# A change to a kernel

A Trainium2 kernel in raw Bass for eight cores. Each change is traced through the code before it is run; then its result is given, and at the end why.

## The inputs

From the reference program:

~~~python
D_MODEL = 1024
BATCH = 1
SEQ = 16384
DEPTH = 1
HEAD_DIM = 64
ATT_GROUPS = ((128, 1), (512, 4), (2048, 16))
HEADS_PER_GROUP = 4
N_ATT_HEADS = HEADS_PER_GROUP * len(ATT_GROUPS)
ATT_WIDTH = N_ATT_HEADS * HEAD_DIM
ATT_MERGED = HEADS_PER_GROUP * HEAD_DIM
BLK = 128
POOL_WINDOWS = (2, 4, 8, 16)
POOL_GROUP_WIDTH = 3 * D_MODEL // 16
POOL_WIDTH = POOL_GROUP_WIDTH * len(POOL_WINDOWS)
D_FF = 4 * D_MODEL
N_IN = 3 * ATT_WIDTH + POOL_WIDTH + 2 * D_MODEL
NORM_EPS = 1e-6
ALIBI_MAX_BIAS = 8.0
def setup_inputs(seed: int = 0) -> dict:
    key = jax.random.key(seed)
    ks = jax.random.split(key, 12)
    f32 = jnp.float32
    def nrm(k, shape, fan_in):
        return jax.random.normal(k, shape, f32) * (fan_in ** -0.5)
    def gain(k, shape):
        return 1.0 + 0.02 * jax.random.normal(k, shape, f32)
    return {
        "x": jax.random.normal(ks[0], (BATCH, SEQ, D_MODEL), f32),
        "norm_mix_g": gain(ks[1], (DEPTH, D_MODEL)),
        "w_in": nrm(ks[2], (DEPTH, D_MODEL, N_IN), D_MODEL),
        "w_att_out": nrm(ks[3], (DEPTH, ATT_MERGED, D_MODEL), ATT_MERGED),
        "w_pool_grp": nrm(ks[4], (DEPTH, len(POOL_WINDOWS), POOL_GROUP_WIDTH, POOL_GROUP_WIDTH),
                          POOL_GROUP_WIDTH),
        "pool_scale": 1.0 + 0.1 * jax.random.normal(ks[5], (DEPTH, POOL_WIDTH), f32),
        "w_pool_out": nrm(ks[6], (DEPTH, POOL_WIDTH, D_MODEL), POOL_WIDTH),
        "w_out": nrm(ks[7], (DEPTH, D_MODEL, D_MODEL), D_MODEL),
        "norm_mlp_g": gain(ks[8], (DEPTH, D_MODEL)),
        "w_mlp_in": nrm(ks[9], (DEPTH, D_MODEL, D_FF), D_MODEL),
        "w_mlp_out": nrm(ks[10], (DEPTH, D_FF, D_MODEL), D_FF),
        "norm_final_g": gain(ks[11], (D_MODEL,)),
    }
~~~

## The kernel

This version passes the check below. Parts that the changes do not touch are left out, as marked.

~~~python
from contextlib import ExitStack
import numpy as np
import concourse.bass as bass
import concourse.mybir as mybir
from concourse.bass_utils import run_bass_kernel_spmd
F32 = mybir.dt.float32
BF16 = mybir.dt.bfloat16
ALU = mybir.AluOpType
AF = mybir.ActivationFunctionType
NCORES = 8
TOK = 2048
KB = 1024
# ... lines 13 to 23 stand in the diff
AHEAD_SQ = 4
ALLB = (0, 1, 2, 3, 4, 5, 6, 7)
# ... lines 26 to 33 stand in the diff
    def __init__(self):
        self.fills = [0] * 8
        self.turn = {}
        self.at = {}
        self.by = {}
    def take(self, key, pool, by):
        i = self.turn.get(pool, 0)
        self.turn[pool] = i + 1
        b = pool[i % len(pool)]
        self.fills[b] += 1
        self.at[key] = (b, self.fills[b])
        self.by[key] = by
def blocks(gi):
# ... lines 47 to 53 stand in the diff
STAT_OF = {i: n for n, (lo, hi) in enumerate(X_STATS) for i in range(lo, hi)}
def chain_shape(key):
    kind = key[0]
    if kind in ("k", "q"):
        return 8, 512
    if kind == "tr":
# ... lines 60 to 71 left out
CH_PARTS = ([(0, 0, 0, 128)], [(0, 128, 0, 64), (1, 0, 64, 64)], [(1, 64, 0, 128)],
            [(2, 0, 0, 128)], [(2, 128, 0, 64), (3, 0, 64, 64)], [(3, 64, 0, 128)])
def maps(gi):
# ... lines 75 to 92 stand in the diff
        n = first + int((i - lo + 1) * step) - at
        out += [("tr", i)] + chains[at:at + 1] + [("hk", i)] + chains[at + 1:at + n]
# ... lines 95 to 124 stand in the diff
    d, nb = DIL[gi], blocks(gi)
    def part(r, j):
        lo, hi = max(j, 1), min(j + 1, nb)
        return r, j, lo, hi - lo + 1
# ... lines 129 to 136 left out
    if gi == 1:
        return [(2 * u + 1, [2 * u, 2 * u + 1]) for u in range(8)]
    return [(9 * p + 2 * q + 2, [9 * p + 2 * q + i for i in range(3)]) for p in range(2) for q in range(4)]
# ... lines 140 to 147 stand in the diff
        if (rr, jj) == (r, j):
            return o, lo
        o += 128 * n
    return None
def columns(gi, tile):
    return 128 * sum(n for _, _, _, n in TILES[gi][tile][1])
# ... lines 154 to 157 left out
    for key in BESIDE[gi]:
        n, w = chain_shape(key)
        at = 0
# ... lines 161 to 169 left out
def units_in(gi, slot):
    return [u for u, (last, _) in enumerate(UNITS[gi]) if last + LAG == slot]
def ended_in(gi, slot):
    return [key for key, _, end in PIECES[gi][slot] if end == chain_shape(key)[0]]
def out_tiles(gi, u):
    return [("pv", gi, u, 0)] if gi == 2 else [("pv", gi, u, hh) for hh in range(2)]
def plan_banks():
# ... lines 177 to 188 stand in the diff
                        by = "dve"
                    elif key[0] == "hk":
# ... lines 191 to 201 stand in the diff
                B.take((what, j, T), ALLB, "act" if what in ("ga", "gp") else "dve")
    for s in range(16):
        for half in range(2):
            B.take(("wo", s, half), ALLB, "dve")
# ... lines 206 to 219 left out
def build():
# ... lines 221 to 234 left out
    pscale_d = dram("pscale", [96, 8])
# ... lines 236 to 242 left out
    with es:
        arena = es.enter_context(nc.sbuf_tensor("arena", [128, ARENA_KB * 256], F32))
        psf = [es.enter_context(nc.psum_tensor("psf%d" % i, [128, 512], F32)) for i in range(8)]
        def V(off_kb, nbytes, dt=F32, pat=None, **kw):
            off = int(off_kb * KB)
            assert off % 4 == 0 and nbytes % 4 == 0 and off + nbytes <= ARENA_KB * KB, (off, nbytes)
            a = arena[:, off // 4:(off + nbytes) // 4]
            if dt == BF16:
                a = a.bitcast(BF16)
            if pat:
                a = a.rearrange(pat, **kw)
            return a
# ... lines 255 to 258 left out
        pscale = small[:, 8:16]
        ss, rs, rstd = small[:, 16:53], small[:, 53:90], small[:, 90:127]
        ss2, ms2, r2 = small[:, 128:144], small[:, 144:160], small[:, 160:176]
        ss3, rs3, rstd3 = small[:, 176:192], small[:, 192:208], small[:, 208:224]
        uThl = V(53.25, 2 * KB, BF16, "p (k t) -> p k t", k=8)
# ... lines 264 to 302 stand in the diff
        H_AT = [176, 180, 189, 193, 197, 201] + list(range(56, 96, 4))
        hbuf = [V(o, 4 * KB) for o in H_AT]
        gmlp_b, gfin_b = V(136, 4 * KB), V(140, 4 * KB)
        hb = [V(128 + 2 * i, 2 * KB, BF16) for i in range(3)]
        junk_c = V(134, 2 * KB, BF16)
# ... lines 308 to 315 left out
        w_att_v = w_att.rearrange("(k p) n -> p k n", p=128)
# ... lines 317 to 321 left out
        B = plan_banks()
        at, by = B.at, B.by
        def sem(name):
            return es.enter_context(nc.semaphore(name))
        ps_full = [sem("ps_full%d" % i) for i in range(8)]
        ps_done = [sem("ps_done%d" % i) for i in range(8)]
        x_in = [sem("x_in%d" % i) for i in range(NX)]
        xh_in = [sem("xh_in%d" % i) for i in range(NXH)]
        h_in = [sem("h_in%d" % i) for i in range(16)]
        w_ready = [sem("w_ready%d" % i) for i in range(NSLOT)]
        d_ready = [[sem("d%d_ready%d" % (what + 1, i)) for i in range(3)] for what in range(2)]
        ident_in, hone_in, gmix_in, pscale_in = sem("ident_in"), sem("hone_in"), sem("gmix_in"), sem("pscale_in")
        btab_in = {gi: sem("btab_in%d" % gi) for gi in (2, 1, 0)}
        ptab_in, grp_in, wat_in, wo_in = sem("ptab_in"), sem("grp_in"), sem("wat_in"), sem("wo_in")
# ... lines 336 to 342 stand in the diff
        def loaded(e, name):
            i = W_ORDER.index(name)
            e.wait_ge(w_ready[i % NSLOT], 16 * (i // NSLOT + 1))
        def d_loaded(e, fg, what):
            e.wait_ge(d_ready[what][fg % 3], 16 * (fg // 3 + 1))
        def full(e, key):
            b, n = at[key]
            e.wait_ge(ps_full[b], n)
            return psf[b]
        def emptied(e, keys):
            last = {}
            for key in keys:
                b, n = at[key]
                last[b] = max(n, last.get(b, 0))
            for b, n in sorted(last.items()):
                e.wait_ge(ps_done[b], n)
        def claim(e, key):
            b, n = at[key]
            if n > 1:
                e.wait_ge(ps_done[b], n - 1)
# ... lines 363 to 370 left out
        def x_loaded(e, i):
            if i <= 16:
                e.wait_ge(x_in[i % NX], 16 * (i // NX + 1))
            else:
                e.wait_ge(xh_in[(i - 17) % NXH], 16 * ((i - 17) // NXH + 1))
        def key_tokens(gi, n):
            d = DIL[gi]
            t0 = (n // d - 1) * 128 * d + n % d
# ... lines 379 to 404 left out
        def pe_program(pe):
# ... lines 406 to 409 left out
            def chain(key, first, end):
# ... lines 411 to 414 left out
                ps = claim(pe, key) if first == 0 else psf[at[key][0]]
# ... lines 416 to 444 left out
                elif kind == "pz":
                    _, cb, b0, _ = key
# ... lines 447 to 459 left out
                elif kind == "wc":
# ... lines 461 to 463 left out
                    for i in range(first, end):
                        g, c0, row, rows = CH_PARTS[m][i // 2]
# ... lines 466 to 470 left out
                else:
                    _, ch, q0 = key
                    cb = ch // 2
# ... lines 474 to 476 left out
                    for i in range(first, end):
                        q, part = divmod(i, len(CH_PARTS[ch]))
                        bl = 1 + q0 * 4 + q
                        g, _, row, rows = CH_PARTS[ch][part]
# ... lines 481 to 494 left out
                    inst.then_inc(ps_full[at[key][0]], 1)
            pe.wait_ge(ident_in, 16)
            for key in INPUT:
# ... lines 498 to 504 stand in the diff
                    o = (r * blocks(gi) + m - 1) * 128
                    return slice(o, o + 128 * n)
                def product(key, h, tile, r, j, m, o, n, start, stop):
                    c, lo = part_at(gi, tile, r, j)
                    c += 128 * (m - lo)
# ... lines 510 to 512 left out
                for slot in range(SLOTS[gi]):
                    if slot < len(TILES[gi]):
                        p, parts = TILES[gi][slot]
                        made(made_of(gi, slot))
                        ps = [claim(pe, ("s", gi, slot, hh)) for hh in range(2)]
                        o = 0
                        for i, (r, j, m, n) in enumerate(parts):
                            for hh in range(2):
                                rows = slice(64 * hh, 64 * hh + 64)
# ... lines 522 to 525 left out
                            o += 128 * n
                    for key, first, end in PIECES[gi][slot]:
                        chain(key, first, end)
# ... lines 529 to 537 stand in the diff
                        if gi == 2:
                            m, p = divmod(u, 2)
                            for hh in range(2):
# ... lines 541 to 558 left out
            pe.wait_ge(wat_in, 16)
            for j in range(8):
                jp = j // 2
# ... lines 562 to 566 left out
                for T in range(4):
# ... lines 568 to 570 left out
                    if j == 0 and T == 0:
                        pe.wait_ge(at_done, 16)
# ... lines 573 to 610 left out
        def targets(key):
# ... lines 612 to 631 left out
            if kind == "v":
                _, gi, n0, n1 = key
                b0 = v_block(gi, n0 % DIL[gi], n0 // DIL[gi])
                dst = Vb[gi][:, b0:b0 + n1 - n0, :].rearrange("p b (c x) -> p (b c) x", c=2)
                dst = dst.rearrange("p b (a n) -> p b a n", n=64)[:, :, 0:3:2, :]
                return [(dst, lambda ps: ps[:, :].rearrange("p (b a n) -> p b a n", a=2, n=64))]
            if kind == "pz":
                _, cb, b0, b1 = key
# ... lines 640 to 644 left out
            if kind == "pool":
                _, ch, q0 = key
                return [(pooled[:, ch, q0 * 512:(q0 + 1) * 512], w512)]
            if kind == "tr":
# ... lines 649 to 667 stand in the diff
                if key[0] == "gt":
                    act.wait_ge(pscale_in, 16)
                    for i in range(4):
                        g, kc = 2 * key[1] + i // 2, i % 2
                        inst = act.activation(out=grpT[0:96, g, kc, :], in_=ps[:, :].bitcast(BF16)[0:96, i * 192:(i + 1) * 192],
                                              func=AF.Copy, scale=pscale[0:96, 2 * g + kc:2 * g + kc + 1])
                else:
                    for dst, cut in targets(key):
                        if key[0] == "q":
                            inst = act.activation(out=dst, in_=cut(ps), func=AF.Copy, scale=0.125)
                        else:
                            inst = act.activation(out=dst, in_=cut(ps), func=AF.Copy)
                inst.then_inc(ps_done[at[key][0]], 1)
            def square(i):
# ... lines 682 to 688 stand in the diff
                    if i == 0:
                        act.wait_ge(eps_set, 1)
                    act.wait_ge(squared, i + 1)
                    act.activation(out=rs[:, lo:hi], in_=ss[:, lo:hi], func=AF.Ln, scale=1.0 / 1024.0, bias=eps_c).then_inc(logged, 1)
                    act.wait_ge(logged, n + 1)
                    act.activation(out=rstd[:, lo:hi], in_=rs[:, lo:hi], func=AF.Exp, scale=-0.5).then_inc(rstd_done, 1)
            for i in range(AHEAD_SQ):
                square(i)
            for key in INPUT:
                if key[0] == "tr":
                    if key[1] + AHEAD_SQ < 17:
# ... lines 700 to 731 stand in the diff
                    for key in ended_in(gi, slot):
                        if by[key] == "act":
                            chain_out(key)
                        if key[0] == "tr" and key[1] + 2 < 37:
                            square(key[1] + 2)
# ... lines 737 to 748 stand in the diff
                    j2, T2 = divmod(it - 2, 4)
                    emptied(act, [("at", j2, T2), ("po", j2, T2)])
                for i, what in enumerate(("ga", "gp")):
                    key = (what, j, T)
                    act.activation(out=sg[it % 2][i], in_=w512(full(act, key)), func=AF.Sigmoid).then_inc(ps_done[at[key][0]], 1)
            def turned_out(s):
                key = ("mtr", s)
                act.activation(out=mT[:, 0:8, s * 128:(s + 1) * 128],
                               in_=full(act, key)[:, :].bitcast(BF16)[:, 0:1024].rearrange("p (c t) -> p c t", c=8),
                               func=AF.Copy).then_inc(ps_done[at[key][0]], 1)
            for s in range(16):
# ... lines 760 to 764 left out
                act.activation(out=junk_c, in_=hbuf[s], func=AF.Square, accum_out=ss2[:, s:s + 1]).then_inc(squared2, 1)
            turned_out(14)
            turned_out(15)
            no = 0
            for fg in range(NFG):
                for a in range(4):
                    for b in range(4):
                        key = ("hid", fg, b, a) if fg == 0 else ("hid", fg, a, b)
                        ps = full(act, key)
                        if no >= 2:
                            emptied(act, [hid_order[no - 2]])
                        act.activation(out=rtmp[no % 2], in_=w512(ps), func=AF.Relu).then_inc(relu_done, 1)
                        no += 1
            for s in range(16):
# ... lines 779 to 783 left out
                act.activation(out=junk_c, in_=hbuf[s], func=AF.Square, accum_out=ss3[:, s:s + 1]).then_inc(squared3, 1)
# ... lines 785 to 788 left out
        def dve_program(dve):
            def chain_out(key):
                ps = full(dve, key)
                if key[0] == "gt":
                    dve.wait_ge(pscale_in, 16)
# ... lines 794 to 805 left out
                inst.then_inc(ps_done[at[key][0]], 1)
            def normed(i):
# ... lines 808 to 814 left out
                dve.scalar_tensor_tensor(out=xn(i), in0=xs(i), scalar=rstd[:, i:i + 1], in1=gmix_b,
                                         op0=ALU.mult, op1=ALU.mult).then_inc(xn_done, 1)
# ... lines 817 to 819 left out
                normed(i)
            for key in INPUT:
                if by[key] == "dve":
# ... lines 823 to 850 stand in the diff
                    for key in ended_in(gi, slot):
                        if by[key] == "dve":
                            chain_out(key)
# ... lines 854 to 872 stand in the diff
                s = sg[it % 2]
                if it >= 2:
                    dve.wait_ge(merged_done, it - 1)
                for i, (gate, what) in enumerate((("ga", "at"), ("gp", "po"))):
                    key = (what, j, T)
                    emptied(dve, [(gate, j, T)])
                    dve.tensor_tensor(out=s[2 + i], in0=w512(full(dve, key)), in1=s[i], op=ALU.mult).then_inc(ps_done[at[key][0]], 1)
                emptied(dve, [("at", j, T), ("po", j, T)])
                dve.tensor_tensor(out=mergedT[:, j, T * 512:(T + 1) * 512], in0=s[2], in1=s[3], op=ALU.add).then_inc(merged_done, 1)
            dve.wait_ge(gmlp_in, 16)
            for s in range(16):
                dve.wait_ge(h_in[s], 16)
                for half in range(2):
                    key = ("wo", s, half)
                    hs = slice(half * 512, (half + 1) * 512)
                    dve.tensor_tensor(out=hbuf[s][:, hs], in0=w512(full(dve, key)), in1=hbuf[s][:, hs],
                                      op=ALU.add).then_inc(ps_done[at[key][0]], 1)
# ... lines 890 to 892 left out
                dve.tensor_tensor(out=hb[s % 3], in0=hbuf[s], in1=gmlp_b, op=ALU.mult).then_inc(hb_done, 1)
            dve.wait_ge(squared2, 16)
            dve.tensor_scalar(out=ms2, in0=ss2, scalar1=1.0 / 1024.0, scalar2=1e-6, op0=ALU.mult, op1=ALU.add).then_inc(ms_done, 1)
            dve.wait_ge(ms_done, 1)
            dve.reciprocal(out=r2, in_=ms2).then_inc(r2_done, 1)
            no = 0
            for fg in range(-1, NFG):
                if fg + 1 < NFG:
                    for a in range(4):
                        for b in range(4):
                            fc, T = (b, a) if fg == -1 else (a, b)
                            key = ("hid", fg + 1, fc, T)
                            ps = full(dve, key)
                            dve.wait_ge(relu_done, no + 1)
                            dve.scalar_tensor_tensor(out=hidT[(fg + 1) % 2][:, fc, T * 512:(T + 1) * 512], in0=w512(ps), scalar=0.0,
                                                     in1=rtmp[no % 2], op0=ALU.max, op1=ALU.mult).then_inc(ps_done[at[key][0]], 1)
                            no += 1
                if 0 <= fg and fg != NFG - 2:
                    if fg == 0:
                        dve.wait_ge(r2_done, 1)
                    for s in range(16):
                        for half in range(2):
# ... lines 915 to 917 left out
                            emptied(dve, [before])
                            dve.scalar_tensor_tensor(out=hbuf[s][:, hs], in0=w512(full(dve, key)), scalar=r2[:, s:s + 1],
                                                     in1=hbuf[s][:, hs], op0=ALU.mult, op1=ALU.add).then_inc(ps_done[at[key][0]], 1)
# ... lines 921 to 932 stand in the diff
            dve.wait_ge(rooted3, s + 1)
            dve.reciprocal(out=rstd3[:, s:s + 1], in_=rs3[:, s:s + 1]).then_inc(inverted3, 1)
            dve.wait_ge(inverted3, s + 1)
            dve.scalar_tensor_tensor(out=hbuf[s], in0=hbuf[s], scalar=rstd3[:, s:s + 1], in1=gfin_b,
                                     op0=ALU.mult, op1=ALU.mult).then_inc(scaled, 1)
        def pool_program(pool):
            one2 = float(np.frombuffer(np.uint32(0x3F803F80).tobytes(), dtype=np.float32)[0])
            def weights(i):
                name = W_ORDER[i]
                if i >= NSLOT:
                    full(pool, W_LAST[W_ORDER[i - NSLOT]])
                if name[:2] == "po":
                    g = int(name[2])
                    pool.dma_start(out=w_at[name][0:96], in_=w_po_v[:, g]).then_inc(w_ready[i % NSLOT], 16)
                    return
                if name[:2] == "pz":
                    col = 2304 + 256 * int(name[2])
                elif name[0] == "g":
                    col = (3072 if name[:2] == "ga" else 4096) + 256 * int(name[2])
                else:
# ... lines 953 to 996 stand in the diff
                w1, w2 = w_d(fg)
                if fg == 0:
                    full(pool, ("gp", 5, 3))
                    full(pool, ("ga", 5, 3))
                elif fg < 3:
# ... lines 1002 to 1014 left out
        def sp_program(sp):
            def load_x(i):
                if i <= 16:
                    if i >= NX:
                        sp.wait_ge(xn_done, i - NX + 1)
                    arrived = x_in[i % NX]
                else:
                    if i >= 17 + NXH:
                        sp.wait_ge(xn_done, i - NXH + 1)
                    arrived = xh_in[(i - 17) % NXH]
                gi, r = X_TILES[i]
                if gi == "main":
                    rows = slice(2048 + r * 128, 2048 + (r + 1) * 128)
                else:
                    rows = slice(2048 - 128 * DIL[gi] + r, 2048, DIL[gi])
                sp.dma_start(out=xs(i), in_=xh[rows, :]).then_inc(arrived, 16)
            def load_btab(gi):
                sp.dma_start(out=btab[gi], in_=btab_d[:, gi * 1024:(gi + 1) * 1024].rearrange("p (h q) -> p h q", h=4)
                             ).then_inc(btab_in[gi], 16)
# ... lines 1034 to 1054 stand in the diff
            sp.dma_start(out=gmlp_b, in_=gmlp_d).then_inc(gmlp_in, 16)
            sp.dma_start(out=gfin_b, in_=gfin_d).then_inc(gfin_in, 16)
            for T in range(4):
                full(sp, ("po", 7, T))
            sp.wait_ge(merged_done, 32)
            for s in range(6, 16):
                sp.dma_start(out=hbuf[s], in_=xh[2048 + s * 128:2048 + (s + 1) * 128, :]).then_inc(h_in[s], 16)
            for s in range(16):
                sp.wait_ge(scaled, s + 1)
                sp.dma_start(out=y[s * 128:(s + 1) * 128, :], in_=hbuf[s]).then_inc(y_out, 16)
            sp.wait_ge(y_out, 16 * 16)
# ... lines 1066 to 1136 left out
~~~

## The check

Each version is built for the chip and then run in the instruction-level simulator with its race detector on. The run must end, and the outputs must be finite and agree with the reference within bounds. A version can fail by a data race, a semaphore race, a deadlock, NaN or inf, wrong values, a read of memory that it has not written, or a refusal by the build. The simulator fills memory that was never written with NaN and refuses most reads of bytes that still belong to an earlier tile.

## Change 1, to the kernel above

~~~diff
--- before.py
+++ after.py
@@ -13,11 +13,11 @@
 ARENA_KB = 207
 NEG = -30000.0
 DIL = (1, 4, 16)
+ORDER = (0, 2, 1)
 NFG = 8
 NX, NXH = 6, 2
 NXN, NXNH = 4, 2
 NUH = 2
-NST = 2
 NPT = 8
 LAG = 1
 AHEAD_STT = 3
@@ -26,8 +26,8 @@
 DENSEB = (5, 6, 7)
 SB = (0, 1, 2)
 PVB = (3, 4)
-W_ORDER = (["k0", "q0", "v0", "k1", "v1", "q1", "k2", "v2", "q2", "pz0", "pz1", "pz2"]
-           + ["po%d" % g for g in range(4)] + [w + str(jp) for jp in range(4) for w in ("ga", "gp")])
+W_ORDER = (["k0", "q0", "v0", "k2", "v2", "q2", "k1", "v1", "q1", "pz0"]
+           + ["po%d" % g for g in range(4)] + ["pz1", "pz2"] + [w + str(jp) for jp in range(4) for w in ("ga", "gp")])
 W_COL = {"q": 0, "k": 768, "v": 1536}
 NSLOT = 5
 class Banks:
@@ -47,7 +47,7 @@
     return 16 // DIL[gi]
 def v_pairs(gi, lo, hi):
     return [("v", gi, n, min(n + 2, hi)) for n in range(lo, hi, 2)]
-X_TILES = [("main", s) for s in range(16)] + [(gi, r) for gi in (0, 1, 2) for r in range(DIL[gi])]
+X_TILES = [("main", s) for s in range(16)] + [(gi, r) for gi in ORDER for r in range(DIL[gi])]
 N_MAIN = 16
 HALO = {t: i for i, t in enumerate(X_TILES)}
 X_STATS = [(0, 1), (1, 2), (2, 3), (3, 4)] + [(i, i + 2) for i in range(4, 16, 2)] + [(i, i + 1) for i in range(16, 37)]
@@ -75,18 +75,21 @@
     return ([("k", gi, c, T) for T in range(4) for c in range(2)] + v_pairs(gi, DIL[gi], 16 + DIL[gi])
             + [("q", gi, c, T) for c in range(2) for T in range(4)])
 def input_order():
-    out = [("tr", i) for i in range(4)]
-    for T in range(4):
-        chains = [("k", 0, 0, T), ("k", 0, 1, T), ("q", 0, 0, T), ("q", 0, 1, T)] + v_pairs(0, 4 * T + 1, 4 * T + 5)
-        for s, chain in enumerate(chains):
-            out.append(chain)
-            if s < 4 and T < 3:
-                out.append(("tr", 4 * T + 4 + s))
-            if T == 3 and s == 0:
-                out.append(("tr", 16))
-            if T == 3 and s == 2:
-                out.append(("hk", 16))
-    return out
+    def kq(w, T):
+        return [(w, 0, 0, T), (w, 0, 1, T)]
+    def v(T):
+        return v_pairs(0, 4 * T + 1, 4 * T + 5)
+    def tr(lo, hi):
+        return [("tr", i) for i in range(lo, hi)]
+    def beside(chains, tiles):
+        out = []
+        for i, chain in enumerate(chains):
+            out += [chain] + tiles[i:i + 1]
+        return out
+    return (tr(0, 4) + kq("k", 0) + tr(4, 8) + kq("k", 1)
+            + beside(kq("q", 0) + kq("q", 1) + v(0) + v(1), tr(8, 12))
+            + beside(kq("k", 2) + kq("q", 2) + v(2), tr(12, 16))
+            + beside(kq("k", 3) + kq("q", 3) + v(3), [("tr", 16)])[:4] + kq("q", 3)[1:] + [("hk", 16)] + v(3))
 def with_halo(chains, first, lo, hi, step):
     out, at = chains[:first], first
     for i in range(lo, hi):
@@ -95,30 +98,39 @@
         at += n
     return out + chains[at:]
 def pooling_maps():
-    def pz(cb):
-        return [("pz", cb, b, min(b + 2, 17)) for b in range(0, 17, 2)]
-    def means(cb):
-        return [("pool", ch, q0) for q0 in range(4) for ch in (2 * cb, 2 * cb + 1)]
     wc = [("wc", m, half) for m in range(6) for half in range(2)]
-    out = pz(0) + [("gt", 0), ("gt", 1)] + means(0) + pz(1)
-    last = means(1) + pz(2)
-    for i, key in enumerate(last):
-        out.append(key)
-        if i >= 4 and i - 4 < 12:
-            out.append(wc[i - 4])
-    return out + means(2)
-BESIDE = {0: with_halo(maps(1), 4, 17, 21, 4), 1: with_halo(maps(2), 1, 21, 37, 1.375), 2: pooling_maps()}
+    out, left = [], []
+    for cb in range(3):
+        pz = [("pz", cb, b, min(b + 2, 17)) for b in range(0, 17, 2)]
+        means = [("pool", ch, q0) for q0 in range(4) for ch in (2 * cb, 2 * cb + 1)]
+        for i, key in enumerate(pz):
+            out.append(key)
+            if cb == 0:
+                if i == 2:
+                    out += [("gt", 0), ("gt", 1)]
+                if i >= 4:
+                    out += wc[i - 4:i - 3]
+            elif 1 <= i <= 2:
+                out += left[i - 1:i] + wc[4 + i:5 + i] if cb == 1 else left[i - 1:i]
+            elif cb == 1 and i >= 3:
+                out += wc[4 + i:5 + i]
+            if i >= 3:
+                out.append(means[i - 3])
+        left = means[6:]
+    return out + left
+BESIDE = {0: with_halo(maps(2), 5, 17, 27, 1.8), 2: with_halo(with_halo(maps(1), 1, 27, 33, 1.5), 22, 33, 37, 3), 1: pooling_maps()}
 W_OF = {"pz": lambda key: ["pz%d" % key[1]], "k": lambda key: ["k%d" % key[1]], "q": lambda key: ["q%d" % key[1]],
         "v": lambda key: ["v%d" % key[1]], "hk": lambda key: [w + str(X_TILES[key[1]][0]) for w in "kv"]}
 INPUT = input_order()
 W_LAST = {}
-for key in INPUT + BESIDE[0] + BESIDE[1] + BESIDE[2]:
+for key in INPUT + [key for gi in ORDER for key in BESIDE[gi]]:
     if key[0] in W_OF:
         for name in W_OF[key[0]](key):
             W_LAST[name] = key
 for g in range(4):
     W_LAST["po%d" % g] = ("wc", 2 if g < 2 else 5, 1)
 W_LAST["po0"], W_LAST["po2"] = ("wc", 1, 1), ("wc", 4, 1)
+assert len(BESIDE[1]) == len(set(BESIDE[1])) == 27 + 2 + 12 + 24
 for jp in range(4):
     W_LAST["ga%d" % jp], W_LAST["gp%d" % jp] = ("ga", 2 * jp + 1, 3), ("gp", 2 * jp + 1, 3)
 def score_tiles(gi):
@@ -140,8 +152,7 @@
 TILES = {gi: score_tiles(gi) for gi in (0, 1, 2)}
 UNITS = {gi: product_units(gi) for gi in (0, 1, 2)}
 SLOTS = {gi: len(TILES[gi]) + LAG for gi in (0, 1, 2)}
-FIRST = {0: 0, 1: len(TILES[0]), 2: len(TILES[0]) + len(TILES[1])}
-SLOT0 = {0: 0, 1: SLOTS[0], 2: SLOTS[0] + SLOTS[1]}
+FIRST = {gi: sum(len(TILES[g]) for g in ORDER[:ORDER.index(gi)]) for gi in ORDER}
 def part_at(gi, tile, r, j):
     o = 0
     for rr, jj, lo, n in TILES[gi][tile][1]:
@@ -177,12 +188,12 @@
     B = Banks()
     for key in INPUT:
         B.take(key, ALLB, "dve" if key[0] in ("tr", "v") else "act")
-    for gi in (0, 1, 2):
+    for gi in ORDER:
         n = 0
         for slot in range(SLOTS[gi]):
             if slot < len(TILES[gi]):
                 for hh in range(2):
-                    B.take(("s", gi, slot, hh), SB, "dve")
+                    B.take(("s", gi, slot, hh), SB, "act")
             for key, first, _ in PIECES[gi][slot]:
                 if first == 0:
                     if key[0] == "tr":
@@ -191,11 +202,11 @@
                         by = "act"
                     else:
                         n += 1
-                        by = ("dve" if n % 4 == 0 else "act") if gi == 1 else ("act" if n % 2 else "dve")
+                        by = ("dve" if n % 4 == 0 else "act") if gi == 2 else ("act" if n % 2 else "dve")
                     B.take(key, DENSEB, by)
             for u in units_in(gi, slot):
                 for key in out_tiles(gi, u):
-                    B.take(key, PVB, "act" if gi == 0 else "dve")
+                    B.take(key, PVB, "act" if gi == 0 and key[3] == 0 else "dve")
     for j in range(8):
         for T in range(4):
             for what in ("ga", "gp", "at", "po"):
@@ -264,39 +275,38 @@
         def ring(i, pat="p (k n) -> p k n", **kw):
             return V(32 + 4 * (i % NSLOT), 4 * KB, BF16, pat, **kw)
         w_at = {name: ring(i, k=2 if name[:2] == "po" else 8) for i, name in enumerate(W_ORDER)}
-        gmix_b = V(124, 4 * KB)
-        junk_a = V(98, 2 * KB, BF16)
-        uT_halo = [V(o, 2 * KB, BF16, "p (k t) -> p k t", k=8) for o in (191, 205)]
+        gmix_b = V(127, 4 * KB)
+        junk_a = V(124, 2 * KB, BF16)
+        uT_halo = [V(o, 2 * KB, BF16, "p (k t) -> p k t", k=8) for o in (193, 195)]
         def xs(i):
-            return V(144 + 4 * (i % NX), 4 * KB) if i <= 16 else V(64 + 4 * ((i - 17) % NXH), 4 * KB)
+            return V(144 + 4 * (i % NX), 4 * KB) if i <= 16 else V(184 + 4 * ((i - 17) % NXH), 4 * KB)
         def xn(i):
-            return V(168 + 2 * (i % NXN), 2 * KB, BF16) if i <= 16 else V((96, 142)[(i - 17) % NXNH], 2 * KB, BF16)
+            return V(168 + 2 * (i % NXN), 2 * KB, BF16) if i <= 16 else V((110, 205)[(i - 17) % NXNH], 2 * KB, BF16)
         def turned_in(i):
             if i < 16:
                 return uT[:, 0:8, i * 128:(i + 1) * 128]
             return uThl if i == 16 else uT_halo[(i - 17) % NUH]
-        q_at, k_at, v_at = {0: 72, 1: 56, 2: 88}, {0: 80, 1: 128, 2: 72}, {0: 100, 1: 176, 2: 100}
+        q_at, k_at, v_at = {0: 112, 1: 136, 2: 176}, {0: 135, 1: 80, 2: 94}, {0: 80, 1: 112, 2: 56}
         n_blk = {gi: (blocks(gi) + 1) * DIL[gi] for gi in (0, 1, 2)}
         Q = {gi: V(q_at[gi], 8 * KB, BF16, "p (c t) -> p c t", c=2) for gi in q_at}
         KT = {gi: V(k_at[gi], 512 * n_blk[gi], BF16, "p (r c j t) -> p r c j t", c=2, j=blocks(gi) + 1, t=128) for gi in k_at}
         Vb = {gi: V(v_at[gi], 768 * n_blk[gi], BF16, "p (b n) -> p b n", n=384) for gi in v_at}
         V_COL = (0, 64, 192, 256)
         def v_block(gi, r, j):
-            return (r // 8) * 16 + j * 8 + r % 8 if gi == 2 else j * DIL[gi] + r
-        sT = [V(193 + 2 * i, 2 * KB) for i in range(NST)]
+            return j * DIL[gi] + r
         pTl = [V(197 + i, KB, BF16) for i in range(NPT)]
         acc = V(144, 32 * KB, F32, "p (h t) -> p h t", h=4)
-        btab = {gi: V((113, 138, 124)[gi], 4 * KB, F32, "p (h q) -> p h q", h=4) for gi in (0, 1, 2)}
-        lnd, rcp = V(96, 2 * KB), V(98, 2 * KB)
+        btab = {gi: V((120, 90, 131)[gi], 4 * KB, F32, "p (h q) -> p h q", h=4) for gi in (0, 1, 2)}
+        lnd, rcp = V(188.5, 2 * KB), V(190.5, 2 * KB)
         aT = V(128, 8 * KB, BF16, "p (c t) -> p c t", c=2)
         pzk = V(176, 17 * 512, BF16, "p (b n) -> p b n", n=256)
-        grp = V(136, 3 * KB, BF16, "p (g k n) -> p g k n", g=4, k=2)
-        grpT = V(139, 3 * KB, BF16, "p (g k n) -> p g k n", g=4, k=2)
+        grp = V(94, 3 * KB, BF16, "p (g k n) -> p g k n", g=4, k=2)
+        grpT = V(97, 3 * KB, BF16, "p (g k n) -> p g k n", g=4, k=2)
         ptab = V(205, 2 * KB, BF16, "p (g r t) -> p g r t", g=4, r=2)
-        ptab0 = V(142, 1 * KB, BF16, "p (g t) -> p g t", g=4)
+        ptab0 = V(127, 1 * KB, BF16, "p (g t) -> p g t", g=4)
         Wc = V(100, 12 * KB, BF16, "p (m n) -> p m n", m=6)
         pooled = V(56, 24 * KB, BF16, "p (m t) -> p m t", m=6)
-        wat = V(185, 4 * KB, BF16, "p (k n) -> p k n", k=2)
+        wat = V(184.5, 4 * KB, BF16, "p (k n) -> p k n", k=2)
         mergedT = V(144, 32 * KB, BF16, "p (k t) -> p k t", k=8)
         sg = [[V(80 + 2 * (4 * i + j), 2 * KB) for j in range(4)] for i in range(2)]
         wo = V(112, 16 * KB, BF16, "p (k n) -> p k n", k=8)
@@ -336,7 +346,7 @@
         gmlp_in, gfin_in = sem("gmlp_in"), sem("gfin_in")
         eps_set, ones_set = sem("eps_set"), sem("ones_set")
         squared, logged, rstd_done, xn_done = sem("squared"), sem("logged"), sem("rstd_done"), sem("xn_done")
-        pt_done, ln_done, rcp_done, at_done = sem("pt_done"), sem("ln_done"), sem("rcp_done"), sem("at_done")
+        biased, ln_done, rcp_done, at_done = sem("biased"), sem("ln_done"), sem("rcp_done"), sem("at_done")
         merged_done, hb_done, squared2, ms_done, r2_done = sem("merged_done"), sem("hb_done"), sem("squared2"), sem("ms_done"), sem("r2_done")
         relu_done, squared3, rooted3, inverted3, scaled, y_out = (sem("relu_done"), sem("squared3"), sem("rooted3"),
                                                                   sem("inverted3"), sem("scaled"), sem("y_out"))
@@ -498,7 +508,7 @@
                 if key[0] in ("k", "q"):
                     made([("tr", 4 * key[3] + s) for s in range(4)])
                 chain(key, 0, chain_shape(key)[0])
-            for gi in (0, 1, 2):
+            for gi in ORDER:
                 K, Vg = KT[gi], Vb[gi]
                 t0 = 2 * FIRST[gi]
                 def columns_of(r, m, n):
@@ -529,9 +539,9 @@
                     for u in units_in(gi, slot):
                         last, tiles = UNITS[gi][u]
                         if u == 0:
-                            pe.wait_ge(ones_set, 2 * gi + 2)
+                            pe.wait_ge(ones_set, 2 * ORDER.index(gi) + 2)
                         made(values_of(gi, u))
-                        pe.wait_ge(pt_done, t0 + 2 * last + 2)
+                        emptied(pe, [("s", gi, t, hh) for t in tiles for hh in range(2)])
                         keys = out_tiles(gi, u)
                         for key in keys:
                             claim(pe, key)
@@ -649,19 +659,21 @@
                 return [(turned_in(key[1]), lambda ps: ps[:, :].bitcast(BF16)[:, 0:1024].rearrange("p (c t) -> p c t", c=8))]
             raise ValueError(key)
         def stage_begins(e, gi):
-            if gi:
-                for key in out_tiles(gi - 1, len(UNITS[gi - 1]) - 1):
+            if gi != ORDER[0]:
+                g = ORDER[ORDER.index(gi) - 1]
+                for key in out_tiles(g, len(UNITS[g]) - 1):
                     full(e, key)
-                emptied(e, [("s", gi - 1, len(TILES[gi - 1]) - 1, hh) for hh in range(2)])
+                emptied(e, [("s", g, len(TILES[g]) - 1, hh) for hh in range(2)])
         def last_reader(no):
-            gi = max(g for g in (0, 1, 2) if 2 * FIRST[g] <= no)
+            gi = [g for g in ORDER if 2 * FIRST[g] <= no][-1]
             slot, hh = divmod(no - 2 * FIRST[gi], 2)
             u = max(u for u, (_, tiles) in enumerate(UNITS[gi]) if slot in tiles)
             return out_tiles(gi, u)[0 if gi == 2 else hh]
-        def acc_of(m):
-            return acc.rearrange("p h (i r) -> p h r i", r=16)[:, :, 2 * m:2 * m + 2, :]
-        def by_two(t):
-            return t.rearrange("p (h r i) -> p h r i", h=2, r=2)
+        def class_of(t, gi, r):
+            d = DIL[gi]
+            return t[..., r:r + (2048 // d - 1) * d + 1:d]
+        def two_classes(t, m):
+            return t.rearrange("p h (i r) -> p h r i", r=16)[:, :, 2 * m:2 * m + 2, :]
         def act_program(act):
             def chain_out(key):
                 ps = full(act, key)
@@ -682,7 +694,9 @@
                 x_loaded(act, i)
                 if i:
                     act.wait_ge(squared, i)
-                act.activation(out=junk_a, in_=xs(i), func=AF.Square, accum_out=ss[:, i:i + 1]).then_inc(squared, 1)
+                if i >= 17 + NXNH:
+                    full(act, ("tr", i - NXNH))
+                act.activation(out=junk_a if i <= 16 else xn(i), in_=xs(i), func=AF.Square, accum_out=ss[:, i:i + 1]).then_inc(squared, 1)
                 n = STAT_OF[i]
                 lo, hi = X_STATS[n]
                 if i == hi - 1:
@@ -700,32 +714,35 @@
                         square(key[1] + AHEAD_SQ)
                 elif by[key] == "act":
                     chain_out(key)
-            def reciprocal_of(m):
-                emptied(act, out_tiles(2, 2 * m + 1))
+            def reciprocal_of(u):
+                r, p = divmod(u, 2)
+                emptied(act, out_tiles(1, u))
                 for hh, den in enumerate((slice(64, 128), slice(0, 64))):
-                    n = 2 * m + hh
-                    if m:
+                    n = 2 * u + hh
+                    if u:
                         act.wait_ge(rcp_done, n - 1)
-                    act.activation(out=by_two(lnd)[den], in_=acc_of(m)[den, hh:4:2], func=AF.Ln).then_inc(ln_done, 1)
+                    act.activation(out=lnd[den, :], in_=class_of(acc[den, 2 * p + hh, :], 1, r), func=AF.Ln).then_inc(ln_done, 1)
                 for hh, den in enumerate((slice(64, 128), slice(0, 64))):
-                    n = 2 * m + hh
+                    n = 2 * u + hh
                     num = slice(64 * hh, 64 * hh + 64)
                     act.wait_ge(ln_done, n + 1)
-                    if m:
+                    if u:
                         act.wait_ge(at_done, n - 1)
                     act.activation(out=rcp[num, :], in_=lnd[den, :], func=AF.Exp, scale=-1.0).then_inc(rcp_done, 1)
             act.wait_ge(xn_done, 17)
-            for gi in (0, 1, 2):
+            for gi in ORDER:
                 t0 = 2 * FIRST[gi]
                 stage_begins(act, gi)
                 for slot in range(SLOTS[gi]):
                     for hh in range(2 if slot < len(TILES[gi]) else 0):
                         no = t0 + 2 * slot + hh
                         n = columns(gi, slot)
-                        emptied(act, [("s", gi, slot, hh)])
+                        key = ("s", gi, slot, hh)
                         if no >= NPT:
                             full(act, last_reader(no - NPT))
-                        act.activation(out=pTl[no % NPT][:, 0:n], in_=sT[no % NST][:, 0:n], func=AF.Exp).then_inc(pt_done, 1)
+                        act.wait_ge(biased, no + 1)
+                        act.activation(out=pTl[no % NPT][:, 0:n], in_=psf[at[key][0]][:, 0:n],
+                                       func=AF.Exp).then_inc(ps_done[at[key][0]], 1)
                     if gi == 0 and slot == 0:
                         square(17)
                         square(18)
@@ -737,12 +754,11 @@
                     for u in units_in(gi, slot):
                         if gi == 0:
                             p, q4 = divmod(u, 4)
-                            for hh in range(2):
-                                key = ("pv", 0, u, hh)
-                                act.activation(out=acc[:, 2 * p + hh, q4 * 512:(q4 + 1) * 512], in_=full(act, key)[:, :],
-                                               func=AF.Copy).then_inc(ps_done[at[key][0]], 1)
-                        if gi == 2 and u % 2:
-                            reciprocal_of(u // 2)
+                            key = ("pv", 0, u, 0)
+                            act.activation(out=acc[:, 2 * p, q4 * 512:(q4 + 1) * 512], in_=full(act, key)[:, :],
+                                           func=AF.Copy).then_inc(ps_done[at[key][0]], 1)
+                        if gi == 1:
+                            reciprocal_of(u)
             for it in range(32):
                 j, T = divmod(it, 4)
                 if it >= 2:
@@ -823,28 +839,24 @@
                     chain_out(key)
                 if key[0] == "tr" and key[1] + AHEAD_STT < 17:
                     normed(key[1] + AHEAD_STT)
-            for gi in (0, 1, 2):
+            for gi in ORDER:
                 t0 = 2 * FIRST[gi]
                 stage_begins(dve, gi)
                 dve.wait_ge(btab_in[gi], 16)
                 for slot in range(SLOTS[gi]):
                     for hh in range(2 if slot < len(TILES[gi]) else 0):
                         p, parts = TILES[gi][slot]
-                        no = t0 + 2 * slot + hh
-                        key = ("s", gi, slot, hh)
-                        ps = full(dve, key)
-                        if no >= NST:
-                            dve.wait_ge(pt_done, no - NST + 1)
+                        ps = full(dve, ("s", gi, slot, hh))
                         tab = btab[gi][:, 2 * p + hh, :]
-                        to = sT[no % NST]
                         if columns(gi, slot) == 512:
-                            dve.tensor_tensor(out=to.rearrange("p (a n) -> p a n", a=2), in0=ps[:, :].rearrange("p (a n) -> p a n", a=2),
-                                              in1=tab.unsqueeze(1).broadcast_to([128, 2, 256]), op=ALU.add).then_inc(ps_done[at[key][0]], 1)
+                            halves = ps[:, :].rearrange("p (a n) -> p a n", a=2)
+                            dve.tensor_tensor(out=halves, in0=halves, in1=tab.unsqueeze(1).broadcast_to([128, 2, 256]),
+                                              op=ALU.add).then_inc(biased, 1)
                         elif columns(gi, slot) == 384:
-                            dve.tensor_tensor(out=to[:, 0:128], in0=ps[:, 0:128], in1=tab[:, 128:256], op=ALU.add)
-                            dve.tensor_tensor(out=to[:, 128:384], in0=ps[:, 128:384], in1=tab, op=ALU.add).then_inc(ps_done[at[key][0]], 1)
+                            dve.tensor_tensor(out=ps[:, 0:128], in0=ps[:, 0:128], in1=tab[:, 128:256], op=ALU.add)
+                            dve.tensor_tensor(out=ps[:, 128:384], in0=ps[:, 128:384], in1=tab, op=ALU.add).then_inc(biased, 1)
                         else:
-                            dve.tensor_tensor(out=to[:, 0:128], in0=ps[:, 0:128], in1=tab[:, 0:128], op=ALU.add).then_inc(ps_done[at[key][0]], 1)
+                            dve.tensor_tensor(out=ps[:, 0:128], in0=ps[:, 0:128], in1=tab[:, 0:128], op=ALU.add).then_inc(biased, 1)
                     if gi == 0 and slot == 0:
                         normed(17)
                         normed(18)
@@ -854,19 +866,25 @@
                         if key[0] == "tr" and key[1] + 2 < 37:
                             normed(key[1] + 2)
                     for u in units_in(gi, slot):
-                        if gi == 1:
+                        if gi == 0:
+                            p, q4 = divmod(u, 4)
+                            key = ("pv", 0, u, 1)
+                            dve.tensor_copy(out=acc[:, 2 * p + 1, q4 * 512:(q4 + 1) * 512],
+                                            in_=full(dve, key)[:, :]).then_inc(ps_done[at[key][0]], 1)
+                        elif gi == 2:
+                            m, p = divmod(u, 2)
+                            key = ("pv", 2, u, 0)
+                            dst = two_classes(acc, m)[:, 2 * p:2 * p + 2]
+                            dve.tensor_tensor(out=dst, in0=full(dve, key)[:, 0:512].rearrange("p (h r i) -> p h r i", h=2, r=2),
+                                              in1=dst, op=ALU.add).then_inc(ps_done[at[key][0]], 1)
+                        else:
                             r, p = divmod(u, 2)
                             for hh in range(2):
                                 key = ("pv", 1, u, hh)
-                                dst = acc[:, 2 * p + hh, r:r + 511 * 4 + 1:4]
+                                dst = class_of(acc[:, 2 * p + hh, :], 1, r)
                                 dve.tensor_tensor(out=dst, in0=full(dve, key)[:, 0:512], in1=dst, op=ALU.add).then_inc(ps_done[at[key][0]], 1)
-                        if gi == 2:
-                            m, p = divmod(u, 2)
-                            key = ("pv", 2, u, 0)
-                            dst = acc_of(m)[:, 2 * p:2 * p + 2]
-                            dve.tensor_tensor(out=dst, in0=by_two(full(dve, key)[:, 0:512]), in1=dst, op=ALU.add).then_inc(ps_done[at[key][0]], 1)
-                            if p and m:
-                                quotients(dve, m - 1)
+                            if u:
+                                quotients(dve, u - 1)
             quotients(dve, 7)
             for it in range(32):
                 j, T = divmod(it, 4)
@@ -921,12 +939,13 @@
                         if fg == NFG - 1 and s:
                             final(dve, s - 1)
             final(dve, 15)
-        def quotients(dve, m):
+        def quotients(dve, u):
+            r, p = divmod(u, 2)
             for hh in range(2):
                 rows = slice(64 * hh, 64 * hh + 64)
-                dst = aT.rearrange("p c (i r) -> p c r i", r=16)[rows, :, 2 * m:2 * m + 2, :]
-                dve.wait_ge(rcp_done, 2 * m + hh + 1)
-                dve.tensor_tensor(out=dst, in0=acc_of(m)[rows, hh:4:2], in1=by_two(rcp)[rows], op=ALU.mult).then_inc(at_done, 1)
+                dve.wait_ge(rcp_done, 2 * u + hh + 1)
+                dve.tensor_tensor(out=class_of(aT[rows, p, :], 1, r), in0=class_of(acc[rows, 2 * p + hh, :], 1, r), in1=rcp[rows, :],
+                                  op=ALU.mult).then_inc(at_done, 1)
         def final(dve, s):
             if s == 0:
                 dve.wait_ge(gfin_in, 16)
@@ -953,44 +972,50 @@
                     col = W_COL[name[0]] + 256 * int(name[1])
                 pool.dma_start(out=w_at[name], in_=w_in_v[:, :, col:col + 256]).then_inc(w_ready[i % NSLOT], 16)
             def set_ones(gi):
-                if gi:
-                    pool.wait_ge(ones_set, 2 * gi)
+                n = ORDER.index(gi)
+                if n:
+                    pool.wait_ge(ones_set, 2 * n)
                 words = V(v_at[gi], 768 * n_blk[gi], F32, "p (b c x) -> p b c x", c=2, x=96)
                 pool.memset(words.rearrange("p b c x -> p (b c) x")[:, :, 32:64], one2).then_inc(ones_set, 1)
-                pool.wait_ge(ones_set, 2 * gi + 1)
-                if gi == 2:
-                    ones = Vb[2].rearrange("p (f j r) n -> p f j r n", f=2, j=2)[:, :, 0, :, :]
-                    ones = ones.rearrange("p f r (c x) -> p f (r c) x", c=2)[:, :, :, 64:128]
-                else:
-                    ones = Vb[gi][:, 0:DIL[gi], :].rearrange("p b (c x) -> p (b c) x", c=2)[:, :, 64:128]
+                pool.wait_ge(ones_set, 2 * n + 1)
+                ones = Vb[gi][:, 0:DIL[gi], :].rearrange("p b (c x) -> p (b c) x", c=2)[:, :, 64:128]
                 pool.tensor_scalar(out=ones, in0=ones, scalar1=hone, scalar2=None, op0=ALU.mult).then_inc(ones_set, 1)
+            def group_done(gi):
+                for hh in range(2):
+                    emptied(pool, [("s", gi, len(TILES[gi]) - 1, hh)])
+                for key in out_tiles(gi, len(UNITS[gi]) - 1):
+                    full(pool, key)
             pool.dma_start(out=ident_b, in_=ident_d).then_inc(ident_in, 16)
-            for i in range(3):
-                weights(i)
+            weights(0)
+            pool.wait_ge(xn_done, 4)
+            weights(1)
+            weights(2)
             pool.wait_ge(hone_in, 16)
             set_ones(0)
+            set_ones(2)
+            full(pool, ("tr", 12))
+            for i in range(3, 5):
+                weights(i)
+            full(pool, ("hk", 18))
+            weights(5)
+            full(pool, ("hk", 22))
+            for i in range(6, 8):
+                weights(i)
+            group_done(0)
             set_ones(1)
-            full(pool, ("tr", 10))
-            for i in range(3, 8):
+            for i in range(8, 13):
                 weights(i)
-            full(pool, ("pv", 0, 7, 0))
-            full(pool, ("pv", 0, 7, 1))
-            emptied(pool, [("s", 0, len(TILES[0]) - 1, hh) for hh in range(2)])
-            set_ones(2)
-            weights(8)
-            weights(9)
-            full(pool, ("pv", 1, 7, 0))
-            full(pool, ("pv", 1, 7, 1))
-            emptied(pool, [("s", 1, len(TILES[1]) - 1, hh) for hh in range(2)])
+            group_done(2)
+            pool.wait_ge(xn_done, 37)
+            full(pool, ("hk", 36))
             pool.dma_start(out=grp[0:96], in_=w_grp_v).then_inc(grp_in, 16)
+            weights(13)
             pool.dma_start(out=ptab, in_=ptab_d.rearrange("p (g r t) -> p g r t", g=4, r=2)).then_inc(ptab_in, 16)
             pool.dma_start(out=ptab0, in_=ptab0_d.rearrange("p (g t) -> p g t", g=4)).then_inc(ptab_in, 16)
-            for i in range(10, 12):
+            pool.dma_start(out=wat, in_=w_att_v).then_inc(wat_in, 16)
+            for i in range(14, len(W_ORDER)):
                 weights(i)
-            pool.dma_start(out=wat, in_=w_att_v).then_inc(wat_in, 16)
-            for i in range(12, len(W_ORDER)):
-                weights(i)
-                if W_ORDER[i] == "gp0":
+                if W_ORDER[i] == "gp1":
                     pool.wait_ge(at_done, 16)
                     pool.dma_start(out=wo, in_=w_out_v).then_inc(wo_in, 16)
             for fg in range(NFG):
@@ -1034,21 +1059,23 @@
             load_x(0)
             load_x(1)
             sp.dma_start(out=gmix_b, in_=gmix_d).then_inc(gmix_in, 16)
-            for i in range(2, 5):
-                load_x(i)
+            load_x(2)
+            load_x(3)
             sp.dma_start(out=hone, in_=hone_d).then_inc(hone_in, 16)
-            for i in range(5, 17):
+            for i in range(4, 19):
                 load_x(i)
             load_btab(0)
-            for i in range(17, 19):
+            load_btab(2)
+            sp.dma_start(out=pscale[0:96, :], in_=pscale_d).then_inc(pscale_in, 16)
+            for i in range(19, 29):
                 load_x(i)
+            for key in out_tiles(0, 7):
+                full(sp, key)
             load_btab(1)
-            sp.dma_start(out=pscale[0:96, :], in_=pscale_d).then_inc(pscale_in, 16)
-            for i in range(19, 37):
+            for i in range(29, 37):
                 load_x(i)
-            sp.wait_ge(xn_done, 37)
-            load_btab(2)
-            for key in [("pool", ch, 3) for ch in range(6)] + [("pv", 2, 15, 0)] + [("wc", m, 1) for m in range(6)]:
+            sp.wait_ge(at_done, 16)
+            for key in [("pool", ch, 3) for ch in range(6)] + [("wc", m, 1) for m in range(6)] + [("ga", 1, 0)]:
                 full(sp, key)
             for s in range(6):
                 sp.dma_start(out=hbuf[s], in_=xh[2048 + s * 128:2048 + (s + 1) * 128, :]).then_inc(h_in[s], 16)
~~~

### Trace

1. Hunks in order.
- `ORDER = (0, 2, 1)` replaces 0, 1, 2; `NST` goes; `W_ORDER` and `X_TILES` follow the new order (tiles 17–32 are group 2, 33–36 group 1).
- `input_order`, `pooling_maps`, `BESIDE` and `W_LAST` are rewritten; `FIRST` is rebuilt and `SLOT0` removed.
- `plan_banks`: "s" is emptied by act; group 0's hh=1 products by dve.
- Memory map: new places for Q, KT, Vb, btab, gmix_b, junk_a, halo xs/xn/uT, lnd, rcp, grp, grpT, ptab0 and wat; `sT` goes; `v_block` is uniform.
- Semaphore `pt_done` becomes `biased`. PE waits for products through `emptied` on "s".
- act: halo square junk goes to `xn(i)`, Exp reads PSUM, one reciprocal per group 1 unit. dve: bias added in place in PSUM.
- pool and sp: new order of loads and waits.

2. `input_order`. The slice in `beside(kq("k", 3) + kq("q", 3) + v(3), [("tr", 16)])[:4]` binds to that call only: k c0, tr16, k c1, q c0. Then `kq("q", 3)[1:]` gives q c1, then hk16, v(3). No chain is lost or doubled. k(T=2) follows tr 8–11 and k(T=3) follows tr 12–15. On act, `square(key[1]+4)` for tr9 comes after q(0,1,0)'s evacuation, before tile 12 is needed. Closed.

3. Does the weight ring deadlock? Indices: k0 0, q0 1, v0 2, k2 3, v2 4, q2 5, k1 6, v1 7, q1 8, pz0 9, po0–3 10–13, pz1 14, pz2 15.
- First trip: `pool.wait_ge(xn_done, 4)` needs no weights. weights(5) follows hk18, which uses k2 and v2, already loaded.
- Middle: weights(8) waits for k2's last reader, hk32; q1's first chain stands after hk33. weights(11) and (12) wait for hk36; q1 was issued earlier.
- Last: pz2 waits for ("wc",1,1), index 3 of wc, placed among the pz0 chains. gp1 (19) waits for pz1's last.

No trip waits on itself.

4. Do group 2's halo keys come too late? hk27–hk32 (r=10..15) now run inside stage 2. The inner `with_halo(maps(1), 1, 27, 33, 1.5)` takes 1, 2, 1, 2, 1, 2 chains, so its first 22 entries end just after hk32, which is entry 20 of 44. The outer insertion starts at 22, exactly that boundary. With two classes per unit pair, r=10 is wanted around slot 10 and r=14 around slot 14 of 17; hk27 is entry 3 and hk32 near the middle. The slot distribution code is left out, but an even spread leaves room.

5. x loads: sp issues 17 and 18, btab0, btab2, then 19–28, waits for pv(0,7), then 29–36. BESIDE[0] holds tr17–tr26 and looks ahead to 28. load_x(28) wants `xn_done` 27, reached by normed(26). No circular wait.

6. SBUF in stage 0 (KiB): Vb2 56–80, Vb0 80–92.75, KT2 94–110, xn 110–112, Q0 112–120, btab0 120–124, junk 124–126, gmix 127–131, btab2 131–135, KT0 135–143.5, xs/xn 144–176, Q2 176–184, halo xs 184–192, uT_halo 193–197, pT 197–205, xn 205–207. Disjoint. `acc` (144–176) replaces xs/xn after `act.wait_ge(xn_done, 17)` and PE's transposes.

7. Stage 2 reuse: KT1 80–90 over Vb0, Q1 136–144 over KT0, Vb1 112–127 over Q0, btab0 and junk. Writers pass `stage_begins`, pool's memset passes `group_done(0)`, and btab1 at 90–94 waits for both pv(0,7) tiles. Since matmuls complete in order, these cover PE's earlier reads.

8. Stage 1 reuse: pzk 176–184.5, wat 184.5–188.5, lnd 188.5–190.5, rcp 190.5–192.5, grp 94–97, grpT 97–100, Wc 100–112, ptab0 127–128, aT 128–136, pooled 56–80. grp, ptab, ptab0 and wat follow `group_done(2)`, `xn_done` 37 and hk36, so gmix and the halo buffers are finished. wo (112–128) waits for `at_done` 16, after the last product, which follows the pieces in its slot.

9. In-place bias. dve writes fp32 to PSUM with one PSUM input; the Trainium skill's PSUM page allows 4-byte writes from VectorE. act reads after `act.wait_ge(biased, no + 1)` and then raises `ps_done`; PE refills after `claim`. Same bank, three engines, serial. In the 384-column case only the second add increments; VectorE's queue is strict FIFO, and the first add, of 128 columns, starts before the second and its drain, so the increment comes after both.

10. Is pT ordered for PE? `emptied(pe, [("s", gi, t, hh) ...])` waits for Exp's own increment on each tile. Reuse: `last_reader(no - NPT)`, four slots back; group 0's shared tile 9p+2q+2 is last read at slot 9p+2q+5, one before the Exp that needs it. Fine.

11. Does dve read acc before act wrote it? act writes heads 0 and 2 in group 0. pv(2,0,0) sits in bank 3, whose `claim` waits for pv(0,7,0)'s evacuation; dve then waits on its `full`. pv(2,1,0) in bank 4 waits for pv(0,7,1). Group 1 follows likewise after pv(2,14) and pv(2,15). Ordered.

12. Reciprocal, u=0: no waits beyond `emptied`. u=1: Ln hh=0 waits `rcp_done` 1, hh=1 waits 2; Exp hh=0 waits `at_done` 1, given by quotients(0), which dve runs after adding unit 1. u=7 ends with `quotients(dve, 7)` and at_done=16. `class_of` with r=3 ends at 2048; 512 elements match `lnd`. Group 1 is last, so acc is complete for that class.

13. Junk in `xn(i)`: for i=19, `full(act, ("tr", 17))` protects PE's read; dve overwrites only after rstd. Closed.

14. pooling_maps: wc indices are 0–4 (cb 0), 5 and 6, then 7–11: twelve. Means with q0=0 need blocks 0–4, there after i=2; q0=3 needs 12–16, run at i=1,2 of the next cb, while pzk's block 12 is rewritten at i=6. The ternary binds as `(left + wc) if cb == 1 else left`. The chain's own waits on pz are left out; a wait for all nine pz chains in a mean placed before the last of them would deadlock, but nothing printed shows one.

15. `v_block` for group 2 is j*16+r; pairs n0, n0+1 stay adjacent, and `set_ones` scales blocks 0–15, the halos. `ones_set` counts 2, 4, 6 match `2 * ORDER.index(gi) + 2`.

16. Weighing: no printed line yields a fault. The riskiest new access is Exp reading a PSUM bank just rewritten by dve, closed by `act.wait_ge(biased, no + 1)`. What remains uncertain is the unseen pooling wait and slot distribution. The forecast is that the version passes.

Verdict before the run: it passes the check (chance of passing: 70 in 100).

### Result

The version passed the check. It also gave the right result on a Trainium2 chip.

## Why change 1 passed

A near version failed with a data race:

~~~text
RaceCondition: Single-core race (core 0)
WRITE(arena) without proper synchronization with prior op WRITE(arena) which is Pool instruction #18, but this WRITE is only synchronized with Pool instructions through #11.
Prior Instruction I-11463 :  PL Memset out=[dt.float32@arena_set+28704:[[52992, 128], [96, 40], [1, 32]]] mode=Const constant=1065369472  update:S[ones_set]++1
Current Instruction I-7930 : ACT Activation out=[dt.bfloat16@arena_set+63488:[[105984, 128], [1, 1024]], dt.float32@arena_set+13421:[[52992, 128], [1, 1]]] in=[dt.float32@arena_set+47104:[[52992, 128], [1, 1024]], 0, 1, 0] func=ActivationFunctionType.Square  update:S[squared]++1
~~~

From that version to this one:

~~~diff
--- before.py
+++ after.py
@@ -113,5 +113,5 @@
             elif 1 <= i <= 2:
                 out += left[i - 1:i] + wc[4 + i:5 + i] if cb == 1 else left[i - 1:i]
-            elif cb == 1:
+            elif cb == 1 and i >= 3:
                 out += wc[4 + i:5 + i]
             if i >= 3:
@@ -119,5 +119,5 @@
         left = means[6:]
     return out + left
-BESIDE = {0: with_halo(maps(2), 5, 17, 27, 1.8), 2: with_halo(with_halo(maps(1), 1, 27, 33, 2), 19, 33, 37, 3), 1: pooling_maps()}
+BESIDE = {0: with_halo(maps(2), 5, 17, 27, 1.8), 2: with_halo(with_halo(maps(1), 1, 27, 33, 1.5), 22, 33, 37, 3), 1: pooling_maps()}
 W_OF = {"pz": lambda key: ["pz%d" % key[1]], "k": lambda key: ["k%d" % key[1]], "q": lambda key: ["q%d" % key[1]],
         "v": lambda key: ["v%d" % key[1]], "hk": lambda key: [w + str(X_TILES[key[1]][0]) for w in "kv"]}
@@ -131,5 +131,5 @@
     W_LAST["po%d" % g] = ("wc", 2 if g < 2 else 5, 1)
 W_LAST["po0"], W_LAST["po2"] = ("wc", 1, 1), ("wc", 4, 1)
-assert len(set(BESIDE[1])) == 27 + 2 + 12 + 24
+assert len(BESIDE[1]) == len(set(BESIDE[1])) == 27 + 2 + 12 + 24
 for jp in range(4):
     W_LAST["ga%d" % jp], W_LAST["gp%d" % jp] = ("ga", 2 * jp + 1, 3), ("gp", 2 * jp + 1, 3)
@@ -695,5 +695,7 @@
                 if i:
                     act.wait_ge(squared, i)
-                act.activation(out=junk_a, in_=xs(i), func=AF.Square, accum_out=ss[:, i:i + 1]).then_inc(squared, 1)
+                if i >= 17 + NXNH:
+                    full(act, ("tr", i - NXNH))
+                act.activation(out=junk_a if i <= 16 else xn(i), in_=xs(i), func=AF.Square, accum_out=ss[:, i:i + 1]).then_inc(squared, 1)
                 n = STAT_OF[i]
                 lo, hi = X_STATS[n]
~~~

The easiest break lay in group 1's value buffer. `v_at[1] = 112` with 20 blocks of 768 bytes fills 112–127 KiB, and `junk_a = V(124, 2 * KB, BF16)` lies inside it. Pool's `set_ones(1)` memsets that buffer after `group_done(0)`, while stage 2 still squares halo tiles 29–36.

The near version wrote every square to `junk_a`. Its message shows this: the ACT output at float32 offset 31744's byte address (bf16 63488, 126976 bytes) is 124 KiB, and the Memset starts at 28704 × 4 = 114816 bytes, 128 bytes into the buffer. The input at 47104 × 4 is 184 KiB, the slot of odd halo tiles. No wait orders a stage-2 Square after Pool's memset, and the checker's rule is that two writes to the same bytes need an ordering.

Here `out=junk_a if i <= 16 else xn(i)` confines `junk_a` to tiles 0–16. `group_done(0)` waits for act's last Exp of group 0, later in act's queue than those squares. The new target, 110 or 205 KiB, is kept by `full(act, ("tr", i - NXNH))`, and dve rewrites it only after the square's statistic.

In the old kernel `junk_a` stood at 98 KiB, below the buffers that started at 100. The near version's repeated `("wc", ...)` chain and other halo spacing are not named by its message.

The trace in hindsight. The forecast was right, but the deciding overlap was not closed outright. Step 7 notes Vb1 "over Q0, btab0 and junk" and then argues only from `stage_begins`, `group_done(0)` and PE's reads; step 13 checks `xn(i)` without saying that moving the square there removes act's stage-2 write from Vb1. Step 16 calls the Exp read riskiest.

Step 12 is false: "u=0: no waits beyond `emptied`". Each Exp also waits for `ln_done`, 1 and then 2, outside `if u`. Step 2 holds, though it does not say why: the square beside tr9 is of tile 13, and by `X_STATS` it closes the statistic that tiles 12 and 13 share.

Step 4's slot spread and step 14's pooling waits rested on left-out lines; the pass settles both for this build.

To carry over. When buffers are moved so that a scratch output shares bytes with a later stage's buffer, list every late writer of the scratch, write-only junk included, and find what orders each against the new owner's first write.
